# A change to a kernel

A Trainium2 kernel in Tile. Each change is traced through the code before it is run; then its result is given, and at the end why.

## The inputs

From the reference program:

~~~python
D_MODEL = 1024
BATCH = 1
SEQ = 256
DEPTH = 2
ATTN_HEADS = 8
ATTN_KV_HEADS = 2
ATTN_HEAD_DIM = D_MODEL // ATTN_HEADS
ATTN_WIDTH = ATTN_HEADS * ATTN_HEAD_DIM
ATTN_KV_WIDTH = ATTN_KV_HEADS * ATTN_HEAD_DIM
ATTN_ROT_DIM = ATTN_HEAD_DIM // 4
IDX_HEADS = 8
IDX_DIM = 64
IDX_ROT_DIM = IDX_DIM // 4
INDEX_TOPK = 256
Q_BLOCK = 128
ROPE_THETA = 500000.0
GDN_HEADS = 8
GDN_DK = 128
GDN_DV = 128
GDN_QK_WIDTH = GDN_HEADS * GDN_DK
GDN_WIDTH = GDN_HEADS * GDN_DV
GDN_QKV_WIDTH = 2 * GDN_QK_WIDTH + GDN_WIDTH
CONV_K = 4
CHUNK = 64
N_BRANCH = 2
NORM_EPS = 1e-6
IN_SPLITS = [
    ATTN_WIDTH,
    ATTN_KV_WIDTH,
    ATTN_KV_WIDTH,
    ATTN_WIDTH,
    IDX_HEADS * IDX_DIM,
    IDX_DIM,
    IDX_HEADS,
    GDN_QKV_WIDTH,
    GDN_WIDTH,
    GDN_HEADS,
    GDN_HEADS,
    N_BRANCH * D_MODEL,
]
IN_COLS = sum(IN_SPLITS)
IN_SPLIT_IDX = [sum(IN_SPLITS[:i + 1]) for i in range(len(IN_SPLITS) - 1)]
N_MIXERS = 4
HEADS_PER_GROUP = 4
NSA_HEADS = HEADS_PER_GROUP
def setup_inputs(seed=0):
    out = dict(first_inputs(seed))
    for name, value in second_inputs(seed + 1).items():
        if name != "x":
            out[name + "_2"] = value
    return out
def setup_inputs(seed=0):
    import zlib
    import numpy as np
    out = dict(_drawn_inputs(seed))
    spreads = {}
    factors = {'gdn_norm_gain': 2.714,
     'nsa_qk_gain_2': 4.113,
     'diff_qk_gain_2': 3.167,
     'gla_norm_2': 3.37,
     'hgrn_norm_2': 3.337,
     'ple_norm_2': 38.636,
     'diff_lambda_2': 4.219,
     'diff_norm_2': 5.619,
     'norm_ffn_2': 3.002}
    for name, (base, spread) in spreads.items():
        noise = np.random.default_rng([zlib.crc32(name.encode()), seed]).standard_normal(out[name].shape)
        drawn = base * np.exp(spread * noise) if base else spread * noise
        out[name] = __import__('jax').numpy.asarray(drawn.astype(out[name].dtype))
    for name, factor in factors.items():
        out[name] = (out[name] * factor).astype(out[name].dtype)
    return out
~~~

## The kernel

This version passes the check below. Parts that the changes do not touch are left out, as marked.

~~~python
import itertools
import math
from contextlib import ExitStack, contextmanager
import numpy as np
import concourse.bass as bass
import concourse.tile as tile
from concourse import mybir
F32 = mybir.dt.float32
F32R = mybir.dt.float32r
BF = mybir.dt.bfloat16
I32 = mybir.dt.int32
U32 = mybir.dt.uint32
# ... lines 13 to 15 left out
PSUM = bass.MemoryType.PSUM
T, D, P = 256, 1024, 128
KD = D // P
# ... lines 19 to 21 left out
def _consts():
# ... lines 23 to 30 left out
    groups = [
        [("ident", (k == m)), lv[8], lv[16], lv[32], lv[64], ("ntri", np.where(m <= k, 0.0, NEG))],
        [("freq", np.broadcast_to(np.concatenate([fa, fi])[None], (P, 24))), ("triu", (k <= m)), ("sl", (k > m)),
# ... lines 34 to 40 left out
    for g, parts in enumerate(groups):
        at = 0
# ... lines 43 to 45 left out
        out.append(np.concatenate([np.asarray(v).astype(np.float32) for _, v in parts], axis=1))
# ... lines 47 to 52 left out
def staggered(items, stages, lag=1):
    n = len(items)
    st = [None] * n
    for i in range(n + lag):
        if i < n:
            st[i] = stages[0](*items[i])
        if i >= lag:
            r = st[i - lag]
            for f in stages[1:]:
                r = f(r, *items[i - lag])
def interleave(*gens):
    gens = list(gens)
    while gens:
        for g in list(gens):
            if next(g, gens) is gens:
# ... lines 68 to 71 left out
def after(k, instructions):
    with ExitStack() as es:
        for i in instructions:
            es.enter_context(k.tc.issue_after(i.ins))
        yield
def raw_tile(k, shape, name="raw"):
    k.nraw += 1
    pool, tag = k.raws[k.nraw % len(k.raws)]
    return pool.tile(shape, F32, tag=tag, name=name)
def load_w(k, srcs, ncol, kb=KD, name="raw"):
    raw = raw_tile(k, [P, kb, ncol], name)
    c = 0
    for src in srcs if isinstance(srcs, (list, tuple)) else [srcs]:
        n = src.shape[1]
        with after(k, k.hold):
            k.last_load = k.nc.sync.dma_start(raw[:, :, c : c + n], src.rearrange("(k p) c -> p k c", p=P))
        c += n
    return raw
def split_tiles(k, shape, name):
    k.nspl += 1
    pool = k.spls[k.nspl % len(k.spls)]
    return pool.tile(shape, F32R, tag="wh", name=name + "hi"), pool.tile(shape, F32R, tag="wl", name=name + "lo")
def split(k, raw_view, shape, room=None):
    nc = k.nc
    if room:
        hi, lo = (room(shape) for _ in range(2))
# ... lines 98 to 108 left out
def loads(k, src, ncol, nk=KD, kload=4):
    for k0 in range(0, nk, kload):
        rows = slice(k0 * P, (k0 + kload) * P)
        yield load_w(k, [q[rows] for q in src] if isinstance(src, list) else src[rows], ncol, kload)
def chunks(k, src, ncol, nk=KD, kload=4, ksub=2, room=None, nroom=4, raws=None):
    for k0, raw in zip(range(0, nk, kload), raws or loads(k, src, ncol, nk, kload)):
        for k1 in range(0, kload, ksub):
            if room and (k0 + k1) // ksub < nroom:
                with after(k, k.last_T):
                    w = zip(*[split(k, raw[:, k1 + j, :], [P, ncol], room) for j in range(ksub)])
            else:
                w = [[t[:, j, :] for j in range(ksub)]
                     for t in split(k, raw[:, k1 : k1 + ksub, :], [P, ksub, ncol])]
            yield k0 + k1, list(w)
def ahead(k, src, ncol, n=2):
    g = chunks(k, src, ncol)
    return itertools.chain([next(g) for _ in range(n)], g)
def proj_tok(k, src, ncol, hl, evac, kload=4, ksub=2, pre=None, lag=1, room=None, nroom=4):
    nc = k.nc
    hi, lo = hl
    nk = hi.shape[1]
    ps = [k.pmm.tile([P, 512], F32, tag="mm", name=f"pt{tt}")[:, :ncol] for tt in range(2)]
    def go(tt, k0, w):
        sl = slice(tt * P, (tt + 1) * P)
        for j in range(ksub):
            kk = k0 + j
            k.last_mm = mm3(nc, ps[tt], hi[:, kk, sl], lo[:, kk, sl], w[0][j], w[1][j], kk == 0, kk == nk - 1)
    late = []
    for c in pre or chunks(k, src, ncol, nk, kload, ksub, room, nroom):
        go(0, *c)
        late.append(c)
        if len(late) > lag:
            go(1, *late.pop(0))
    evac(0, ps[0])
    for c in late:
        go(1, *c)
    evac(1, ps[1])
def mm_ch(nc, o, wh, wl, hi, lo, sl=slice(0, T)):
    for kk in range(KD):
        r = mm3(nc, o[:, sl], wh[:, kk, :], wl[:, kk, :], hi[:, kk, sl], lo[:, kk, sl], kk == 0, kk == KD - 1)
    return r
def proj_ch_steps(k, src, ncol, hl, evac, lw=256):
    nc = k.nc
    hi, lo = hl
    for l0 in range(0, ncol, lw):
        n = min(lw, ncol - l0)
        raw = load_w(k, src[:, l0 : l0 + n], n)
        ps = k.pmm.tile([P, 512], F32, tag="mm", name="pc")
        done = []
        for c0 in range(0, n, P):
            w = min(P, n - c0)
            wh, wl = split(k, raw[:, :, c0 : c0 + w], [P, KD, w])
# ... lines 161 to 165 left out
        yield
# ... lines 167 to 173 left out
def sumsq(k, ss, tt, j, x, junk):
    k.nc.scalar.activation(junk, x, AF.Square, scale=D**-0.5, accum_out=ss[:, tt, j : j + 1])
# ... lines 176 to 181 left out
def next_gain(k):
    if k.gains:
        k.gain = k.nrm.tile([P, D], F32, tag="gain", name="gain", bufs=1)
        k.nc.sync.dma_start(k.gain, k.gains.pop(0).partition_broadcast(P))
def tile_T(k, hl, src, tt, qs=(0, 1)):
    nc = k.nc
    hi, lo = hl
    sl = slice(tt * P, (tt + 1) * P)
    for q in qs:
        pool, tag, bufs = ((k.pmm, "mm", None), (k.pmx, "gd", 2))[tt]
# ... lines 192 to 195 left out
        h = hi[:, 4 * q : 4 * q + 4, sl]
        act = nc.scalar.copy(h, pt)
        dve = nc.vector.tensor_sub(lo[:, 4 * q : 4 * q + 4, sl], pt, h)
        k.last_T = k.last_T[-2:] + [act, dve]
def new_T(k):
    return [k.xt.tile([P, KD, T], F32R, tag="x" + n, name="x" + n) for n in "hl"]
def norm_T(k, xn=None, between=None, n=2):
    nc = k.nc
    hl = new_T(k)
    if xn is None:
        xn = k.wraw.tile([P, 2, D], F32, tag="raw", name="xn")
    for tt in range(2):
        r = rms(k, k.ss, tt)
        for h in halves(D):
            nc.vector.scalar_tensor_tensor(xn[:, tt, h], k.x[:, tt, h], r, k.gain[:, h], op0=ALU.mult, op1=ALU.mult)
        with ExitStack() as es:
            if between and tt:
                next(between)
                es.enter_context(k.tc.issue_after(k.last_mm.ins))
            tile_T(k, hl, xn[:, tt], tt)
    if between and n > 1:
        with k.tc.issue_after(k.last_mm.ins):
            interleave(between)
    next_gain(k)
    return hl
def gain_T(k, xn):
    nc = k.nc
    hl = new_T(k)
    for tt in range(2):
        for q, h in enumerate(halves(D)):
            nc.vector.tensor_tensor(xn[:, tt, h], k.x[:, tt, h], k.gain[:, h], op=ALU.mult)
            tile_T(k, hl, xn[:, tt], tt, (q,))
# ... lines 228 to 234 stand in the diff
def final_norm_T(k, ss1, ss3):
    nc = k.nc
    hl = new_T(k)
    xn = k.wraw.tile([P, 2, D], F32, tag="raw", name="xn")
    r1s = []
    for tt in range(2):
        r1 = rms(k, ss1, tt)
        q = k.nrm.tile([P, 1], F32, tag="fq", name="fq")
        nc.vector.tensor_mul(q, r1, r1)
        s3 = k.nrm.tile([P, 1], F32, tag="fs", name="fs")
        nc.vector.tensor_add(s3, ss3[:, tt, 0:1], ss3[:, tt, 1:2])
        nc.vector.scalar_tensor_tensor(s3, s3, q, k.eps, op0=ALU.mult, op1=ALU.add)
        r2 = k.nrm.tile([P, 1], F32, tag="nr", name="nr", bufs=4)
        k.last_pool = powm(k, r2, s3, -0.5)
        nc.vector.tensor_mul(r2, r2, r1)
        for h in halves(D):
            nc.vector.scalar_tensor_tensor(xn[:, tt, h], k.x[:, tt, h], r2, k.gain[:, h], op0=ALU.mult, op1=ALU.mult)
        tile_T(k, hl, xn[:, tt], tt)
        r1s.append(r1)
    with k.tc.issue_after(k.last_pool.ins):
        for tt in range(2):
# ... lines 256 to 267 left out
def setup(k, a):
# ... lines 269 to 271 left out
    k.x = cp.tile([P, 2, D], F32, name="x")
    for tt in range(2):
        for h in halves(D):
# ... lines 275 to 289 left out
    for tt in range(2):
        for j, h in enumerate(halves(D)):
            sumsq(k, k.ss, tt, j, k.x[:, tt, h], k.pmm.tile([P, 512], F32, tag="mm", name="junk"))
    k.pk = [packed(k, a, 0)]
def packed(k, a, l):
    nc = k.nc
    raw = k.nrm.tile([P, P], F32, tag="pkraw", name="pkraw", bufs=1)
    nc.sync.dma_start(raw[0:96], a["conv_w"][l].rearrange("k (b c) -> (k b) c", c=P))
    pt = k.pmm.tile([P, 512], F32, tag="mm", name="pkt")[:, :96]
    nc.tensor.transpose(pt, raw[:96], k.ident[:96, :96])
# ... lines 300 to 312 left out
def rope_setup(k, a):
    nc = k.nc
    cp = k.const
    with k.tc.tile_pool(name="rope", bufs=1) as sp:
# ... lines 317 to 321 left out
        for tt in range(2):
# ... lines 323 to 332 left out
        rest = 2 * math.pi
        sh = 8
        pieces = []
        for _ in range(3):
            c = math.floor(rest * 2.0**sh) / 2.0**sh
            pieces.append(c)
            rest -= c
            sh += 11
        pieces.append(rest)
# ... lines 342 to 368 left out
def block1_layer(k, a, l, hl, pre):
# ... lines 370 to 372 left out
    sm, big, un, one = k.b1pools
    if True:
        def bigt(name):
            return big.tile([P, 2048], F32, tag="big", name=name)
        def pst(name):
            return k.pmx.tile([P, 512], F32, tag="mx", bufs=3, name=name)
        def gdt(name):
            return k.pmx.tile([P, 512], F32, tag="gd", name=name)
# ... lines 381 to 390 left out
        proj_tok(k, None, 512, hl, ev_qi, pre=pre)
# ... lines 392 to 425 left out
        def conv(cb, ps):
# ... lines 427 to 432 left out
            th = sm.tile([P, T], F32, tag="w1", name="th", bufs=6)
            nc.scalar.activation(th, acc, AF.Tanh, scale=0.5)
            return acc, th
        def silu2(out, acc, th):
            nc.vector.scalar_tensor_tensor(out, th, 1.0, acc, op0=ALU.add, op1=ALU.mult)
        def ev_qk(kind, dst):
            def ev(cb, ps):
                h = cb
                acc, th = conv(cb + (8 if kind == "k" else 0), ps)
                silu2(dst[:, h, :], acc, th)
                sq = sm.tile([P, T], F32, tag="w1", name="sq", bufs=6)
                nc.gpsimd.tensor_tensor(sq, dst[:, h, :], dst[:, h, :], op=ALU.mult)
                for tt in range(2):
                    nc.tensor.matmul(rss[kind][:, tt, h : h + 1], sq[:, tt * P : (tt + 1) * P], k.ones,
                                     start=True, stop=True)
            return ev
        def conv_steps(c0, ev):
            return proj_ch_steps(k, w[:, c0 : c0 + 1024], 1024, hl, ev)
# ... lines 451 to 467 left out
        for tt in range(2):
# ... lines 469 to 498 left out
        nc.tensor.matmul(gp[:, 16:24], c["sl"], g[:, 0, :], start=True, stop=True)
# ... lines 500 to 519 left out
        def inverse(tt, U):
            sl = slice(tt * P, (tt + 1) * P)
# ... lines 522 to 533 left out
            yield
            for u in U:
                kkp = v4(gdt("kk"))
                u.at = un.tile(bc, F32, tag="at", name="at")
                for h, hh in enumerate(u.hs):
                    nc.tensor.matmul(kkp[:, h, :], kc[:, hh, sl], kc[:, hh, sl], start=True, stop=True)
# ... lines 540 to 549 left out
            yield
# ... lines 551 to 564 left out
            yield
# ... lines 566 to 571 left out
            for s in (8, 16):
                ev = lambda ap: ap.rearrange("p h (b two s) -> p h b two s", two=2, s=s)
                cv = lambda ap: ap.rearrange("p h (b s) -> p h b s", s=s)
                yield
                for u in U:
# ... lines 577 to 579 left out
                    nc.gpsimd.memset(ev(u.V)[:, :, :, 1, :], 0.0)
                yield
                for u in U:
# ... lines 583 to 586 left out
                    nc.scalar.copy(cv(u.X), ev(xp)[:, :, :, 0, :])
                yield
                for u in U:
# ... lines 590 to 592 left out
                    nc.scalar.copy(ev(u.V)[:, :, :, 0, :], cv(vp))
                yield
                for u in U:
# ... lines 596 to 599 left out
                    yo4 = ev(u.Y)[:, :, :, 1, :]
                    nc.vector.tensor_sub(yo4, yo4, cv(up))
            for s in (32, 64):
                prs = [(slice(b, b + s), slice(b + s, b + 2 * s)) for b in range(0, P, 2 * s)]
                yield
                for u in U:
                    xp = v4(gdt("xp"))
                    u.X = un.tile([P, 4, 64], F32, tag="X", name="X")
                    for ev_, _ in prs:
                        for h in range(4):
                            nc.tensor.matmul(xp[ev_, h, :s], u.Y[ev_, h, ev_], k.ident[ev_, ev_], start=True, stop=True)
                    for ev_, _ in prs:
                        nc.scalar.copy(u.X[ev_, :, :s], xp[ev_, :, :s])
                yield
                for u in U:
# ... lines 615 to 619 left out
                    for _, od_ in prs:
                        nc.scalar.copy(u.V[od_, :, :s], vp[od_, :, :s])
                yield
# ... lines 623 to 630 left out
            yield
        def outputs(tt, U):
            sl = slice(tt * P, (tt + 1) * P)
            col = lambda t_, hh: t_[:, tt * 8 + hh : tt * 8 + hh + 1]
            for u in U:
                kqp = v4(gdt("kq"))
                for h, hh in enumerate(u.hs):
                    nc.tensor.matmul(kqp[:, h, :], kc[:, hh, sl], qc[:, hh, sl], start=True, stop=True)
                nc.vector.tensor_tensor(u.d, u.d, kqp, op=ALU.mult)
            yield
            for u in U:
                if tt == 1:
                    ks = v4(gdt("ks"))
                    ng = un.tile(bc, F32, tag="C", name="ng")
                    for h, hh in enumerate(u.hs):
                        nc.tensor.matmul(ks[:, h, :], kc[:, hh, sl], St[:, hh, :], start=True, stop=True)
# ... lines 647 to 650 left out
            yield
# ... lines 652 to 658 left out
            yield
# ... lines 660 to 665 left out
            yield
# ... lines 667 to 672 left out
            yield
            for u in U:
                if tt == 1:
# ... lines 676 to 678 left out
                    for h, hh in enumerate(u.hs):
                        nc.tensor.matmul(qs[:, h, :], qc[:, hh, sl], St[:, hh, :], start=True, stop=True)
# ... lines 681 to 683 left out
            yield
        U = [units(), units()]
        interleave(inverse(0, U[0]))
        def ev_v(cb, ps):
            acc, th = conv(cb + 16, ps)
            silu2(th, acc, th)
            pt = pst("vtp")
            for tt in range(2):
                nc.tensor.transpose(pt[:, tt * P : (tt + 1) * P], th[:, tt * P : (tt + 1) * P], k.ident)
# ... lines 693 to 695 left out
        def ev_z(b, j):
            def ev(tt, ps):
                th = sm.tile([P, 512], F32, tag="w2", name="gth", bufs=2)
                nc.scalar.activation(th, ps, AF.Tanh, scale=0.5)
                o = G[b][:, tt, j * 512 : (j + 1) * 512]
                nc.vector.scalar_tensor_tensor(o, th, 1.0, ps, op0=ALU.add, op1=ALU.mult)
                if b == 0:
                    v = oaf[:, tt, j * 512 : (j + 1) * 512]
                    nc.gpsimd.tensor_tensor(v, v, o, op=ALU.mult)
            return ev
        def ev_g(b, j):
            def ev(tt, ps):
                th = sm.tile([P, 512], F32, tag="w2", name="gth", bufs=2)
                nc.scalar.activation(th, ps, AF.Tanh, scale=0.5)
                o = (oaf if b == 0 else k.x)[:, tt, j * 512 : (j + 1) * 512]
                nc.vector.scalar_tensor_tensor(o, th, 1.0, o, op0=ALU.add, op1=ALU.mult)
                if b == 1:
                    v = o.rearrange("p (h d) -> p h d", h=4)
                    nc.gpsimd.tensor_tensor(v, v, k.gng[l][:, None, :].to_broadcast([P, 4, P]), op=ALU.mult)
            return ev
        def gate(b, j):
            proj_tok(k, w[:, 7256 + b * 1024 + j * 512 : 7256 + b * 1024 + (j + 1) * 512], 512, hl, ev_g(b, j))
        def zed(b, j):
            c0 = (1536, 6216)[b] + j * 512
            proj_tok(k, w[:, c0 : c0 + 512], 512, hl, ev_z(b, j))
        G = [None, k.x]
        other = [(zed, 0), (zed, 1), (gate, 0), (gate, 1)]
        for i, _ in enumerate(itertools.chain(conv_steps(3144, ev_qk("q", qc)), conv_steps(5192, ev_v))):
# ... lines 724 to 740 left out
        for tt in range(2):
# ... lines 742 to 760 left out
            for _ in range(8):
# ... lines 762 to 773 left out
        def ev_qa(hg):
            def ev(tt, ps):
                qt = sm.tile([P, 512], F32, tag="w2", name="qa", bufs=2)
                nc.scalar.copy(qt, ps)
                rope(k, nc.gpsimd, sm, qt, 4, P, 16, tt, 0)
                pt = pst("qat")
                for m in range(4):
                    nc.tensor.transpose(pt[:, m * P : (m + 1) * P], qt[:, m * P : (m + 1) * P], k.ident)
                nc.scalar.copy(qaT[:, hg * 4 : hg * 4 + 4, tt * P : (tt + 1) * P],
                               pt.rearrange("p (m t) -> p m t", m=4))
            return ev
# ... lines 785 to 793 left out
        proj_tok(k, w[:, 1024:1536], 512, hl, ev_kv)
        for hg in range(2):
            proj_tok(k, w[:, hg * 512 : (hg + 1) * 512], 512, hl, ev_qa(hg))
        oa = bigt("oa").rearrange("p (t h d) -> p t h d", t=2, h=8)
        sc = P**-0.5
        def at_a(tt, hp):
# ... lines 800 to 806 left out
            mx = sm.tile([P, 2], F32, tag="mx", name="mx", bufs=3)
            nc.vector.tensor_reduce(mx, lp[:, :, :S], axis=AX.X, op=ALU.max)
            nc.vector.tensor_scalar(mx, mx, -sc, None, op0=ALU.mult)
            su = sm.tile([P, 2], F32, tag="su", name="su", bufs=3)
            pr = sm.tile([P, 2, T], F32, tag="p2", name="pr", bufs=3)
            for j in range(2):
                nc.scalar.activation(pr[:, j, :S], lp[:, j, :S], AF.Exp, scale=sc, bias=mx[:, j : j + 1],
# ... lines 814 to 845 left out
        if l == 1:
            fg = bigt("fg")[:, :D]
            nc.sync.dma_start(fg, a["final_gain"].partition_broadcast(P))
        k.after = k.last_split
        ml = [big.tile([P, KD, T], F32R, tag="big", name="m" + n) for n in "hl"]
        wo = a["w_out"][l]
        pre = ahead(k, wo[:, :512], 512)
        left = iter([(un, t) for t in ("d", "at", "C", "V", "Y", "ut", "d") for _ in range(2)] + [(sm, "w2")] * 2)
        def room(shape):
            pool, tag = next(left)
# ... lines 856 to 876 left out
        def ev_o(j):
            def ev(tt, ps):
                js = slice(j * 512, (j + 1) * 512)
                o = k.x[:, tt, js]
                if l == 0:
                    nc.vector.tensor_add(o, xr[:, tt, js], ps)
                    sumsq(k, ss1, tt, j, o, ps)
                else:
                    r = xr[:, tt, js]
                    nc.vector.tensor_add(r, r, ps)
                    sumsq(k, ss1, tt, j, r, ps)
                    nc.vector.tensor_mul(o, r, fg[:, js])
                    sumsq(k, k.ss, tt, j, o, ps)
            return ev
        proj_tok(k, None, 512, ml, ev_o(0), pre=pre)
        proj_tok(k, wo[:, 512:], 512, ml, ev_o(1), lag=4, room=room)
        if l == 0:
            pre = qi_ahead(k, a, 1)
            hl = norm_T(k)
            nc.gpsimd.dma_start(k.xd[1], k.x)
            return hl, pre
        pre = dqk_ahead(k, a, 0)
        return final_norm_T(k, ss1, k.ss), pre
def setup_b1(k, a, es):
    nc = k.nc
    xs = es.enter_context(k.tc.tile_pool(name="xdram", bufs=1, space=bass.MemoryType.DRAM))
    k.xd = [a["x"].rearrange("o (t p) d -> p (o t) d", p=P), xs.tile([P, 2, D], F32, name="xd")]
# ... lines 904 to 911 left out
def open_pools(k, es, raw_bufs=4, spl_bufs=3):
    tc = k.tc
    k.const = es.enter_context(tc.tile_pool(name="const", bufs=1))
    k.pmm = es.enter_context(tc.tile_pool(name="pmm", bufs=3, space=PSUM))
    k.pmx = es.enter_context(tc.tile_pool(name="pmx", bufs=2, space=PSUM))
    k.wraw = es.enter_context(tc.tile_pool(name="wraw", bufs=raw_bufs))
    k.wspl = es.enter_context(tc.tile_pool(name="wspl", bufs=spl_bufs))
    k.xt = es.enter_context(tc.tile_pool(name="xt", bufs=1))
    k.nrm = es.enter_context(tc.tile_pool(name="nrm", bufs=2))
    k.nsplit = 0
    k.spls = [k.wspl]
    k.nspl = -1
    k.nraw = 0
    k.last_T = []
    k.hold = []
    k.raws = [(k.wraw, "raw")]
# ... lines 928 to 943 left out
        r.on = cp.tile([P, 3, 64], F32, name=f"on{l}")
# ... lines 945 to 956 left out
def prepare_b2(k):
    nc = k.nc
    cp = k.const
    pt = k.pmm.tile([P, 512], F32, tag="mm", name="pct")[:, :70]
# ... lines 961 to 964 left out
    mx = cp.tile([P, 2], F32, name="lbm")
    ee = cp.tile([P, 4], F32, name="lbe")
    nc.vector.tensor_tensor(mx, lb[:, 0:2], lb[:, 2:4], op=ALU.max)
    for i in range(2):
        nc.vector.tensor_sub(ee[:, 2 * i : 2 * i + 2], lb[:, 2 * i : 2 * i + 2], mx)
    nc.scalar.activation(ee, ee, AF.Exp)
    nc.vector.tensor_add(mx, ee[:, 0:2], ee[:, 2:4])
    nc.vector.reciprocal(mx, mx)
    for i in range(2):
        nc.vector.tensor_mul(ee[:, 2 * i : 2 * i + 2], ee[:, 2 * i : 2 * i + 2], mx)
# ... lines 975 to 977 left out
    nc.vector.tensor_add(mx, ee[:, 0:2], ee[:, 2:4])
    nc.vector.tensor_sub(k.lb[:, 2:4], mx, ee[:, 0:2])
# ... lines 980 to 1000 left out
def block2_mixers(k, a, l, hl, pre):
# ... lines 1002 to 1006 left out
    with ExitStack() as es:
        sm = es.enter_context(tc.tile_pool(name=f"b2s{l}", bufs=2))
        one = es.enter_context(tc.tile_pool(name=f"b2o{l}", bufs=1))
        def pst(name):
            return k.pmx.tile([P, 512], F32, tag="mx", bufs=3, name=name)
        def gdt(name):
            return k.pmx.tile([P, 512], F32, tag="gd", name=name)
# ... lines 1014 to 1017 left out
        mix = one.tile([P, 2, D], F32, name="mix")
# ... lines 1019 to 1041 left out
        proj_tok(k, None, 512, hl, ev_dqk, pre=pre)
        if l == 0:
            with after(k, k.last_T):
# ... lines 1045 to 1054 left out
        proj_tok(k, w[:, 0:512], 512, hl, ev_n)
        proj_tok(k, [w[:, 512:652], w[:, 1164:1420]], 396, hl, ev_nd)
        nr = one.tile([P, 2, 6], F32, name="nr")
        for tt in range(2):
# ... lines 1059 to 1070 left out
        for tt in range(2):
# ... lines 1072 to 1084 left out
            sl = slice(tt * P, (tt + 1) * P)
            nc.scalar.copy(qT[:, :, sl], pt[:, :256].rearrange("p (m t) -> p m t", m=2))
            nc.scalar.copy(kTs[:, sl], pt[:, 256:384])
            nc.scalar.copy(kTw[:, sl], pt[:, 384:512])
# ... lines 1089 to 1092 left out
        def compressed():
# ... lines 1094 to 1105 left out
            BT = [n2("BT").rearrange("p (m n) -> p m n", m=16) for _ in range(2)]
# ... lines 1107 to 1119 left out
            yield
            for j in range(2):
                hp = gdt("hp")[:, :256]
                raws = [load_w(k, a["nsa_cmp_w1_2"][l, j, q * 1024 : (q + 1) * 1024, :], 256) for q in range(2)]
                for m in range(16):
                    nc.tensor.matmul(hp[32 * (m % 4) : 32 * (m % 4) + 32], BT[j][:, m], raws[m // 8][:, m % 8, :],
# ... lines 1126 to 1128 left out
                yield
# ... lines 1130 to 1132 left out
                th = n2("cth")[:, :32].rearrange("p (b n) -> p b n", b=2)
                nc.scalar.activation(th, ht, AF.Tanh, scale=0.5)
                nc.vector.scalar_tensor_tensor(th, th, 1.0, ht, op0=ALU.add, op1=ALU.mult)
                nc.vector.tensor_scalar(hid[:, j], th[:, :, :15], 0.5, None, op0=ALU.mult)
                yield
# ... lines 1138 to 1158 left out
            yield
# ... lines 1160 to 1164 left out
            yield
# ... lines 1166 to 1182 left out
            yield
# ... lines 1184 to 1196 left out
            yield
# ... lines 1198 to 1203 left out
        def softmax_map(lp, S, n, sc, name):
            mx = sm.tile([P, n], F32, tag="mx", name="mx", bufs=8)
            nc.vector.tensor_reduce(mx, lp, axis=AX.X, op=ALU.max)
            nc.vector.tensor_scalar(mx, mx, -sc, None, op0=ALU.mult)
            su = sm.tile([P, n], F32, tag="su", name="su", bufs=12)
            pr = n2(name).rearrange("p (n s) -> p n s", n=n)
            for j in range(n):
                nc.scalar.activation(pr[:, j, :S], lp[:, j, :], AF.Exp, scale=sc, bias=mx[:, j : j + 1],
# ... lines 1212 to 1221 left out
        def nsa_a(kind, tt, m):
            S = P * (tt + 1)
            sl = slice(tt * P, (tt + 1) * P)
            lps = [pst(f"nl{j}").rearrange("p (n s) -> p n s", n=2) for j in range(2)]
            for n, kT in enumerate((kTs, kTw)):
                for j in range(2):
                    rows = slice(64 * j, 64 * j + 64)
                    nc.tensor.matmul(lps[j][:, n, :S], qT[rows, m, sl], kT[rows, :S], start=True, stop=False)
# ... lines 1230 to 1253 left out
        def diff_a(kind, tt, par):
            S = P * (tt + 1)
            sl = slice(tt * P, (tt + 1) * P)
            lps = [pst(f"dl{cc}").rearrange("p (n s) -> p n s", n=2) for cc in range(2)]
            for n in range(2):
                for cc in range(2):
                    rows = slice(32 * (2 * par + cc), 32 * (2 * par + cc) + 32)
                    nc.tensor.matmul(lps[cc][:, n, :S], dT[rows, n, sl], dT[rows, 2 + n, :S], start=True, stop=False)
# ... lines 1262 to 1297 left out
        next(comp)
# ... lines 1299 to 1331 left out
        proj_tok(k, w[:, 1676:1948], 272, hl, ev_vr, kload=4, ksub=4)
        pt = k.pmm.tile([P, 512], F32, tag="mm", name="glt")
        for tt in range(2):
# ... lines 1335 to 1339 left out
        gp = k.pmm.tile([P, 512], F32, tag="mm", name="gp")[:, :T]
# ... lines 1341 to 1350 left out
        last, tc.cur_priority = tc.cur_priority, first
        for _ in comp:
            pass
        first, tc.cur_priority = tc.cur_priority, last
# ... lines 1355 to 1362 left out
        for tt in range(2):
            sl = slice(tt * P, (tt + 1) * P)
            nc.tensor.matmul(dgp[:, tt, 0:4], pgk[:, 0, sl], c["bd32"], start=True, stop=True)
            for cb in range(2):
                nc.tensor.matmul(dgp[:, tt, 4 + 2 * cb : 6 + 2 * cb], pgk[:, 1 + cb, sl], c["bd64"],
# ... lines 1368 to 1370 left out
        for tt in range(2):
# ... lines 1372 to 1383 left out
        for i, s in enumerate(LEVELS):
# ... lines 1385 to 1410 left out
            for tt in range(2):
                sl = slice(tt * P, (tt + 1) * P)
                hs = slice(tt * 64, (tt + 1) * 64)
                nc.tensor.matmul(pg[:, tt], Kt[:, 0, sl], Qg[:, :, hs], start=True, stop=True)
                for cb in range(2):
                    nc.tensor.matmul(ph[:, tt, 2 * cb : 2 * cb + 2], Kt[:, 1 + cb, sl], Qh[:, cb, :, hs],
# ... lines 1417 to 1430 left out
        last = lambda n: b4[:, :, n, 63:64].to_broadcast([P, 3, 64])
        nc.vector.tensor_tensor(E4[:, :, 1, :], last(1), b4[:, :, 1, :], op=ALU.subtract)
        nc.vector.tensor_tensor(E4[:, :, 0, :], last(0), b4[:, :, 0, :], op=ALU.subtract)
        nc.vector.tensor_tensor(E4[:, :, 0, :], E4[:, :, 0, :], last(1), op=ALU.add)
        nc.vector.tensor_copy(E4[:, :, 2, :], b4[:, :, 2, :])
        nc.vector.tensor_tensor(E4[:, :, 3, :], b4[:, :, 3, :], last(2), op=ALU.add)
# ... lines 1437 to 1449 left out
        last, tc.cur_priority = tc.cur_priority, first
# ... lines 1451 to 1455 left out
        tc.cur_priority = last
        def silu2(out, ps, n):
            th = w2("sth")[:, :n]
            nc.scalar.activation(th, ps, AF.Tanh, scale=0.5)
            nc.vector.scalar_tensor_tensor(out, th, 1.0, ps, op0=ALU.add, op1=ALU.mult)
# ... lines 1461 to 1463 left out
        proj_tok(k, w[:, 1948:2204], 256, hl, lambda tt, ps: silu2(og[:, tt, 0, :], ps, 256), kload=8, ksub=4)
        proj_tok(k, w[:, 2716:3228], 512, hl, ev_rio)
# ... lines 1466 to 1468 left out
        pre = ahead(k, wo[:, :512], 512)
        for tt in range(2):
# ... lines 1471 to 1490 left out
        def ev_o(j):
            def ev(tt, ps):
                o = k.x[:, tt, j * 512 : (j + 1) * 512]
                nc.vector.tensor_add(o, o, ps)
                sumsq(k, k.ss, tt, j, o, ps)
            return ev
        proj_tok(k, None, 512, ml, ev_o(0), pre=pre)
        raws = list(loads(k, wo[:, 512:], 512))
        setup = ple_setup(k, a, l)
        next(setup)
        left = iter([t[:, h] for t in (k.lvl.tile([P, n], F32R, tag=tag, name="left")
                                       for tag, n in (("AT", 2 * D), ("qbg", D), ("qbh", D)))
                     for h in halves(t.shape[1])])
        def room(shape):
            t = next(left, None)
            if t is None:
# ... lines 1507 to 1511 left out
        proj_tok(k, None, 512, ml, ev_o(1), lag=4, pre=chunks(k, None, 512, room=room, raws=raws))
# ... lines 1513 to 1516 left out
def ple_setup(k, a, l):
    nc = k.nc
    pr = raw_tile(k, [P, 2, 256], "ple_p")
    nc.sync.dma_start(pr, a["p_2"][l, 0].rearrange("(t p) d -> p t d", p=P))
    raw = load_w(k, a["ple_w_proj_2"][l], D, 2)
    k.ple_load = k.last_load
    ph = k.wspl.tile([P, 2, T], F32R, tag="wh", name="ple_h")
    pl = k.wspl.tile([P, 2, T], F32R, tag="wl", name="ple_l")
    pt = k.pmm.tile([P, 512], F32, tag="mm", name="plet").rearrange("p (a b) -> p a b", a=2)
    for j in range(2):
        for tt in range(2):
            nc.tensor.transpose(pt[:, j, tt * P : (tt + 1) * P], pr[:, tt, j * P : (j + 1) * P], k.ident)
    nc.scalar.copy(ph, pt)
    nc.vector.tensor_sub(pl, pt, ph)
    gp, k.gp_every = k.gp_every, 1
    ws = [[[t[:, i, :] for i in range(2)] for t in split(k, raw[:, :, h], [P, 2, 512])] for h in halves(D)]
    k.gp_every = gp
    def ev(h):
        return lambda tt, ps: nc.scalar.activation(k.pp[:, tt, h], ps, AF.Copy, scale=0.5)
    for h, w in zip(halves(D), ws):
        yield
# ... lines 1538 to 1549 stand in the diff
        def f(tt, ps):
            th = sm.tile([P, 512], F32, tag="h", name="pth")
            nc.scalar.activation(th, ps, AF.Tanh, scale=rs[tt])
# ... lines 1553 to 1567 stand in the diff
        k.pp = one.tile([P, 2, D], F32, name="ple_pp")
        wg, wu, wd = a["ffn_w_gate_2"][0], a["ffn_w_up_2"][0], a["ffn_w_down_2"][0]
        def room(shape):
            return sm.tile(shape, F32R, tag="room", name="wr", bufs=16)
        def down(tt, fb, hh, hl_, ds):
            ts = slice(tt * P, (tt + 1) * P)
            for j in range(2):
                k.last_mm = mm3(nc, acc[tt][j], hh[:, ts], hl_[:, ts], *ds[j], fb == 0, fb == F // P - 1)
        NF = F // P
        prev = []
        for f0 in range(0, F, 256):
            rg = load_w(k, wg[:, f0 : f0 + 256], 256)
            ru = load_w(k, wu[:, f0 : f0 + 256], 256)
            if f0 == 0:
                pre = [split(k, r[:, :, :P], [P, KD, P]) for r in (rg, ru)]
                hi, lo = norm_T(k, between=setup)
                acc = [[k.pmx.tile([P, 512], F32, tag=("mx", "gd")[tt], bufs=(3, 2)[tt], name=f"fa{tt}{j}")
                        for j in range(2)] for tt in range(2)]
            rd = load_w(k, wd[f0 : f0 + 256, :], D, 2)
            for b in range(2):
                cs = slice(b * P, (b + 1) * P)
                gu = k.pmm.tile([P, 512], F32, tag="mm", name="gu")
                for i, r in enumerate((rg, ru)):
                    ws = split(k, r[:, :, cs], [P, KD, P]) if f0 or b else pre[i]
                    mm_ch(nc, gu[:, i * T : (i + 1) * T], *ws, hi, lo)
                th = sm.tile([P, T], F32, tag="fth", name="fth", bufs=3)
                nc.scalar.activation(th, gu[:, :T], AF.Tanh, scale=0.5)
                nc.vector.scalar_tensor_tensor(th, th, 1.0, gu[:, :T], op0=ALU.add, op1=ALU.mult)
                nc.vector.scalar_tensor_tensor(th, th, 0.5, gu[:, T:], op0=ALU.mult, op1=ALU.mult)
                hh = sm.tile([P, T], F32R, tag="fh", name="hh", bufs=3)
                hl_ = sm.tile([P, T], F32R, tag="fl", name="hl", bufs=3)
                nc.scalar.copy(hh, th)
                nc.gpsimd.tensor_sub(hl_, th, hh)
                fb = f0 // P + b
                prev.append((fb, hh, hl_, rd[:, b, :]))
                if 0 < fb < NF - 2 or fb == NF - 1:
                    pb, ph, pl, dw = prev.pop(0)
                    dh, dl = split(k, dw, [P, D])
                    for tt in range(2):
                        down(tt, pb, ph, pl, [(dh[:, h], dl[:, h]) for h in halves(D)])
        new_ss(k)
        last = [(fb, hh, hl_, [split(k, dw[:, h], [P, 512], room) for h in halves(D)]) for fb, hh, hl_, dw in prev]
        for tt in range(2):
            with tc.issue_after(k.last_mm.ins):
                for q in last:
# ... lines 1613 to 1617 left out
        ple(k, a, l, sm, ple_ahead(k, a, l), room)
        pre = dqk_ahead(k, a, 1)
        return norm_T(k), pre
def moe(k, a, l, setup):
    nc, tc = k.nc, k.tc
    c = k.c
    with (
        tc.tile_pool(name="mo", bufs=2) as sm,
        tc.tile_pool(name="mo1", bufs=1) as tok,
        tc.tile_pool(name="mo2", bufs=1) as one,
        tc.tile_pool(name="wraw2", bufs=5) as k.wraw2,
        tc.tile_pool(name="wspl2", bufs=2) as wspl2,
    ):
        k.const = one
        ch = tok.tile([P, 2, D], F32R, tag="xh", name="ch")
        cl = tok.tile([P, 2, D], F32R, tag="xl", name="cl")
        load_consts(k, a, "cst3")
        k.pp = one.tile([P, 2, D], F32, name="ple_pp")
        xn = k.wraw.tile([P, 2, D], F32, tag="raw", name="xn")
        rw = k.nrm.tile([P, KD, 12], F32, tag="pk0", name="rw", bufs=1)[:, :, :8]
        nc.scalar.dma_start(rw, a["moe_router_2"][0].rearrange("(k p) c -> p k c", p=P))
        rs = k.nrm.tile([P, 2, KD, 8], F32R, tag="pkraw", name="rs", bufs=1)
        rh, rl = rs[:, 0], rs[:, 1]
        nc.scalar.copy(rh, rw)
        nc.vector.tensor_sub(rl, rw, rh)
        hi, lo = norm_T(k, xn, setup, 1)
        mxt = lambda name: k.pmx.tile([P, 512], F32, tag="mx", bufs=3, name=name)
        with after(k, k.last_T):
            for tt in range(2):
                nc.scalar.copy(ch[:, tt], xn[:, tt])
                (nc.vector if tt else nc.gpsimd).tensor_sub(cl[:, tt], xn[:, tt], ch[:, tt])
# ... lines 1649 to 1656 left out
        for tt in range(2):
# ... lines 1658 to 1661 left out
        i8 = one.tile([P, 2, 8], U32, name="i8")
        i8f = one.tile([P, 2, 8], F32, name="i8f")
        s1 = one.tile([P, 2, 8], F32, name="sel1")
        s2 = one.tile([P, 2, 8], F32, name="sel2")
        sel = one.tile([P, 2, 8], F32, name="sel")
        for tt in range(2):
            nc.vector.max(m8[:, tt], lg[:, tt])
            nc.vector.max_index(i8[:, tt], m8[:, tt], lg[:, tt])
            nc.vector.tensor_copy(i8f[:, tt], i8[:, tt])
            nc.vector.tensor_scalar(s1[:, tt], io8, i8f[:, tt, 0:1], None, op0=ALU.is_equal)
            nc.vector.tensor_scalar(s2[:, tt], io8, i8f[:, tt, 1:2], None, op0=ALU.is_equal)
            nc.vector.tensor_add(sel[:, tt], s1[:, tt], s2[:, tt])
        pp_ = mxt("pos")[:, :16]
        nc.tensor.matmul(pp_, c["su"], sel.rearrange("p t e -> p (t e)"), start=True, stop=False)
        nc.tensor.matmul(pp_[:, 8:16], onesm, sel[:, 0], start=False, stop=True)
        pos = one.tile([P, 2, 8], F32, name="pos")
        nc.vector.tensor_copy(pos, pp_.rearrange("p (t e) -> p t e", t=2))
        k.raws = [(k.wraw2, "raw")] * 5 + [(k.wraw, "raw")] * 4 + [(k.xt, "xh"), (k.xt, "xl")]
        k.nraw = -1
        k.spls = [k.wspl] * 3 + [wspl2] * 2
        k.nspl = -1
        k.xt = tok
        wt = one.tile([P, 2, 2], F32, name="wt")
        cmb = one.tile([P, 2, 8], F32, name="cmb")
        nc.vector.tensor_tensor(wt[:, :, 1], m8[:, :, 1], m8[:, :, 0], op=ALU.subtract)
        nc.scalar.activation(wt[:, :, 1], wt[:, :, 1], AF.Exp)
        nc.vector.tensor_scalar(wt[:, :, 0], wt[:, :, 1], 1.0, None, op0=ALU.add)
        nc.vector.reciprocal(wt[:, :, 0], wt[:, :, 0])
        nc.vector.tensor_mul(wt[:, :, 1], wt[:, :, 1], wt[:, :, 0])
        for tt in range(2):
            nc.vector.tensor_scalar(cmb[:, tt], s1[:, tt], wt[:, tt, 0:1], None, op0=ALU.mult)
            nc.vector.scalar_tensor_tensor(cmb[:, tt], s2[:, tt], wt[:, tt, 1:2], cmb[:, tt],
                                           op0=ALU.mult, op1=ALU.add)
        wg, wu, wd = a["moe_w_gate_2"][0], a["moe_w_up_2"][0], a["moe_w_down_2"][0]
        def gather(e, base):
            oh = sm.tile([P, 2, 2, P], F32R, tag="oh", name="oh", bufs=1)
            io = c["iota"][:, base : base + P]
            at = lambda v, tt, i: v[:, tt, e + i : e + i + 1]
            for i in range(2):
                for tt in range(2):
                    k.last_dve = nc.vector.tensor_scalar(oh[:, tt, i], io, at(pos, tt, i), at(sel, tt, i),
                                                         op0=ALU.is_equal, op1=ALU.mult)
            xg = [sm.tile([P, KD, 2, P], F32R, tag=f"xg{i}", name=f"xg{i}", bufs=1) for i in range(2)]
            for i, src in enumerate((ch, cl)):
                for q in range(4):
                    ps = k.pmx.tile([P, 512], F32, tag="mx", bufs=3, name="gat").rearrange("p (b s) -> p b s", b=2)
# ... lines 1708 to 1715 left out
            for i in range(2):
                ow = sm.tile([P, 2, P], F32, tag="ow", name="ow", bufs=1)
                pt = k.pmx.tile([P, 512], F32, tag="mx", bufs=3, name="owt")[:, :T]
# ... lines 1719 to 1728 left out
        def gate_up(e, f0, xg, done):
            gu = []
            for nm, wm in (("g", wg), ("u", wu)):
                ps = k.pmm.tile([P, 512], F32, tag="mm", name="m" + nm)
                for k0 in range(0, KD, 4):
                    raw = load_w(k, wm[e, k0 * P : (k0 + 4) * P, f0 : f0 + 512], 512, 4)
                    for k1 in range(0, 4, 2):
                        with after(k, router):
                            wh, wl = split(k, raw[:, k1 : k1 + 2], [P, 2, 512])
# ... lines 1738 to 1748 left out
        def transp(h):
            pt = k.pmx.tile([P, 512], F32, tag="mx", bufs=3, name="hT").rearrange("p (b s) -> p b s", b=4)
# ... lines 1751 to 1753 left out
            hl_ = sm.tile([P, 4, P], F32R, tag="hl", name="hl")
# ... lines 1755 to 1757 left out
        def down(e, f0, h2, st):
            if f0 == 0:
                st.acc = [k.pmx.tile([P, 512], F32, tag="gd", name=f"ya{j}") for j in range(2)]
            for b0 in range(0, 4, 2):
                raw = load_w(k, wd[e, f0 + b0 * P : f0 + (b0 + 2) * P, :], D, 2)
                for b in range(2):
                    dh, dl = split(k, raw[:, b], [P, D])
                    ft = (f0 // P) + b0 + b
                    for j in range(2):
                        js = slice(j * 512, (j + 1) * 512)
                        mm3(nc, st.acc[j], h2[0][:, b0 + b], h2[1][:, b0 + b], dh[:, js], dl[:, js],
                            ft == 0, ft == F // P - 1)
            if f0 + 512 < F:
                return
            ws, st.ohT = st.back
            st.y = yh, yl = split_tiles(k, [P, D], "y")
            for j in range(2):
                js = slice(j * 512, (j + 1) * 512)
                nc.scalar.activation(yh[:, js], st.acc[j], AF.Copy, scale=ws)
                nc.vector.scalar_tensor_tensor(yl[:, js], st.acc[j], ws, yh[:, js], op0=ALU.mult, op1=ALU.subtract)
        def scatter(e, st):
# ... lines 1779 to 1790 stand in the diff
            nxt = gather(0, base)
            if base == 0:
                router.append(k.last_dve)
            prev = done = None
            for e, f0 in steps:
                if f0 == 0:
                    st = K()
                    st.xg, st.back = nxt[e % 2]
                h = gate_up(e, f0, st.xg, done)
                done = None
                router.clear()
                if f0 == 1024:
                    k.hold = []
                if f0 == F - 512 and e % 2 and e < 7:
                    nxt = gather(e + 1, base)
                if base == 0 and (e, f0) == (0, 1024):
                    counts()
                if prev:
                    down(*prev)
                    if f0 == 0:
                        done = e - 1, prev[3]
                prev = (e, f0, transp(h), st)
            down(*prev)
            scatter(e, st)
        def counts():
            ptot = mxt("ptot")[:1, :8]
            for tt in range(2):
                nc.tensor.matmul(ptot, k.ones, sel[:, tt], start=tt == 0, stop=tt == 1)
            cnt = one.tile([1, 1], F32, name="cnt")
            cnti = one.tile([1, 1], I32, name="cnti")
            nc.vector.tensor_reduce(cnt, ptot, axis=AX.X, op=ALU.max)
            nc.vector.tensor_copy(cnti, cnt)
            k.ntok = nc.values_load(cnti[0:1, 0:1], min_val=0, max_val=T)
        new_ss(k)
# ... lines 1825 to 1843 stand in the diff
        'gla_norm_2', 'hgrn_lb_logits_2', 'hgrn_norm_2', 'norm_ffn_2', 'ffn_w_gate_2', 'ffn_w_up_2', 'ffn_w_down_2',
        'moe_router_2', 'moe_w_gate_2', 'moe_w_up_2', 'moe_w_down_2', 'ple_norm_2', 'ple_w_gate_2', 'ple_w_proj_2']
def program(tc, a, out):
    with ExitStack() as es:
        k = K()
        k.nc, k.tc = tc.nc, tc
        open_pools(k, es)
        a = dict(a, out=out)
        setup(k, a)
        cp = k.const
        with k.tc.tile_pool(name="const1", bufs=1) as k.const:
            load_consts(k, a, "cst1")
            rope_setup(k, a)
            pre = qi_ahead(k, a, 0)
            hl = norm_T(k)
            setup_b1(k, a, es)
            with ExitStack() as e1:
                k.b1pools = [e1.enter_context(tc.tile_pool(name="b1" + n, bufs=b))
                             for n, b in (("s", 2), ("b", 6), ("u", 2), ("o", 1))]
                for l in range(2):
                    hl, pre = block1_layer(k, a, l, hl, pre)
        k.const = cp
        with ExitStack() as e2:
            setup_b2(k, a, e2)
            hl, pre = ffn_dense(k, a, 0, block2_mixers(k, a, 0, hl, pre))
            ple1 = block2_mixers(k, a, 1, hl, pre)
        k.const = cp
        moe(k, a, 1, ple1)
def kernel(**inputs):
# ... lines 1873 to 1876 left out
    for name in _INS + list(CONSTS):
# ... lines 1878 to 1880 left out
    out = nc.dram_tensor("out", (1, T, D), F32, kind="ExternalOutput").ap()
# ... lines 1882 to 1885 left out
~~~

## The check

Each version is built for the chip and then run in the instruction-level simulator with its race detector on. The run must end, and the outputs must be finite and agree with the reference within bounds. A version can fail by a data race, a semaphore race, a deadlock, NaN or inf, wrong values, a read of memory that it has not written, or a refusal by the build. The simulator fills memory that was never written with NaN and refuses most reads of bytes that still belong to an earlier tile. Tile gives a tile its slot at its first write; tiles of one tag take their slots in the order in which the code first writes them, while other ready work may be reordered; a deadlock over slots is found when the kernel is built. The race detector takes semaphore waits and drains, with what follows from them, as order. Queue order serves between TensorE's matmuls and transposes, except in the row-tile case below; on another engine it does not order a compute instruction's write after an earlier compute instruction's read, whatever the distance. It also counts as data races, when nothing orders them, two engines on one PSUM bank and 32-partition quadrant, reads included; two matmuls from different row tiles of one tiling mode into one bank and quadrant; and two Pool instructions in which different Q7 cores both read or both write the same 16 partitions, the cores being counted from each operand's start partition. A wait on an engine's compute instruction covers its earlier compute instructions. Most reads of SBUF or PSUM bytes last written under another tensor's name are refused, padding included.

## Change 1, to the kernel above

~~~diff
--- before.py
+++ after.py
@@ -228,7 +228,7 @@
     rs = []
     for tt in range(2):
         r = rms(k, k.ss, tt)
-        nc.vector.tensor_scalar(r, r, 0.5, None, op0=ALU.mult)
+        nc.gpsimd.tensor_scalar(r, r, 0.5, 0.0, op0=ALU.mult, op1=ALU.add)
         rs.append(r)
     next_gain(k)
     return hl, rs
@@ -1538,12 +1538,10 @@
         proj_tok(k, None, 512, (ph, pl), ev(h), pre=[(0, w)])
 def ple_ahead(k, a, l):
     return ahead(k, a["ple_w_gate_2"][l][:, :512], 512)
-def ple(k, a, l, sm, pre, room=None, raws=None, xn=None):
+def ple(k, a, l, sm, pre, room=None, ot=None):
     nc = k.nc
     wg = a["ple_w_gate_2"][l]
-    if xn is None:
-        xn = k.wraw.tile([P, 2, D], F32, tag="raw", name="xn")
-    hl, rs = gain_T(k, xn)
+    hl, rs = gain_T(k, k.wraw.tile([P, 2, D], F32, tag="raw", name="xn"))
     if l == 0:
         new_ss(k)
     def ev(j):
@@ -1553,15 +1551,25 @@
             sl = slice(j * 512, (j + 1) * 512)
             nc.vector.scalar_tensor_tensor(th, th, 1.0, k.pp[:, tt, sl], op0=ALU.add, op1=ALU.mult)
             o = k.x[:, tt, sl]
-            nc.vector.tensor_add(o, o, th)
-            if l == 0:
+            if ot is None:
+                nc.vector.tensor_add(o, o, th)
                 sumsq(k, k.ss, tt, j, o, ps)
             else:
-                nc.sync.dma_start(a["out"][0, tt * P : (tt + 1) * P, sl], o)
+                nc.vector.tensor_add(ot[:, tt, sl], o, th)
+                nc.sync.dma_start(a["out"][0, tt * P : (tt + 1) * P, sl], ot[:, tt, sl])
         return f
-    proj_tok(k, None, 512, hl, ev(0), pre=pre)
-    proj_tok(k, wg[:, 512:], 512, hl, ev(1), lag=1 if room is None else 4, room=room,
-             pre=raws and chunks(k, None, 512, raws=raws))
+    def later(g):
+        while True:
+            with after(k, k.last_T if ot is not None else []):
+                c = next(g, None)
+            if c is None:
+                return
+            yield c
+    proj_tok(k, None, 512, hl, ev(0), pre=later(pre))
+    if room is None:
+        proj_tok(k, None, 512, hl, ev(1), pre=later(chunks(k, wg[:, 512:], 512)))
+    else:
+        proj_tok(k, wg[:, 512:], 512, hl, ev(1), lag=4, room=room)
 def ffn_dense(k, a, l, setup):
     nc, tc = k.nc, k.tc
     with tc.tile_pool(name="ff", bufs=2) as sm, tc.tile_pool(name="ff1", bufs=1) as one:
@@ -1779,12 +1787,16 @@
             for tt in range(2):
                 for j in range(2):
                     js = slice(j * 512, (j + 1) * 512)
-                    ps = k.pmx.tile([P, 512], F32, tag="mx", bufs=3, name="sc")
+                    if e == 7 and tt and j:
+                        ps = k.pmm.tile([P, 512], F32, tag="mm", name="sc")
+                    else:
+                        ps = k.pmx.tile([P, 512], F32, tag="mx", bufs=3, name="sc")
                     for i, y in enumerate(st.y):
                         nc.tensor.matmul(ps, st.ohT[:, tt * P : (tt + 1) * P], y[:, js], start=i == 0, stop=i == 1)
                     o = k.x[:, tt, js]
-                    nc.vector.tensor_add(o, o, ps)
+                    add = nc.vector.tensor_add(o, o, ps)
                     if e == 7:
+                        k.last_x = [add]
                         sumsq(k, k.ss, tt, j, o, ps)
         def experts(base):
             steps = [(e, f0) for e in range(8) for f0 in range(0, F, 512)]
@@ -1825,19 +1837,17 @@
         router = []
         k.hold = [k.ple_load]
         experts(0)
-        k.raws = [(k.wraw, "raw")]
-        k.spls = [wspl2]
-        raws = list(loads(k, a["ple_w_gate_2"][l][:, :512], 512))
-        raws2 = list(loads(k, a["ple_w_gate_2"][l][:, 512:], 512))
-        pre = chunks(k, None, 512, raws=raws)
-        pre = itertools.chain([next(pre) for _ in range(2)], pre)
-        k.raws = [(k.wraw2, "raw")] * 5
-        k.spls = [k.wspl]
+        def rest(ot):
+            with after(k, k.last_x):
+                pre = ple_ahead(k, a, l)
+            ple(k, a, l, sm, pre, ot=ot)
+        ot = k.wraw2.tile([P, 2, D], F32, tag="raw", name="ot")
+        k.raws = k.raws[5:]
+        k.nraw = -1
+        rest(ot)
         with tc.If(k.ntok > P):
             experts(P)
-        k.spls = [k.wspl] * 3 + [wspl2] * 2
-        k.nspl = -1
-        ple(k, a, l, sm, pre, raws=raws2, xn=k.wraw2.tile([P, 2, D], F32, tag="raw", name="xn"))
+            rest(ot)
 _INS = ['x', 'positions', 'norm_gain', 'w_in', 'conv_w', 'a_log', 'dt_bias', 'gdn_norm_gain', 'idx_k_gain', 'w_out',
         'final_gain', 'p_2', 'norm_attn_2', 'w_in_2', 'w_out_2', 'nsa_cmp_pos_2', 'nsa_cmp_w1_2', 'nsa_cmp_w2_2',
         'nsa_qk_gain_2', 'diff_qk_gain_2', 'diff_lambda_2', 'diff_norm_2', 'gla_w_gate2_2', 'gla_b_gate_2',
~~~

### Trace

**Step 1. The hunks.**
- `@@ -228`: the halving of `r` in `gain_T` moves from VectorE to GpSimd, with `op1=ALU.add` of 0.0. It touches one [128,1] tile per `tt`.
- `@@ -1538`: `ple` loses `raws` and `xn` and gains `ot`; `xn` always comes from `k.wraw`, tag "raw".
- `@@ -1553`: with `ot`, the sum goes to `ot[:, tt, sl]` and is stored from there; `k.x` is no longer overwritten. A wrapper `later` puts `issue_after` edges on the splits.
- `@@ -1779`: for `e == 7 and tt and j` the scatter's PSUM tile comes from `k.pmm`, tag "mm"; `k.last_x` records the add.
- `@@ -1825`: the final `ple` runs once before the `If` on `k.ntok > P`, and again inside it after `experts(P)`. `ot` takes a `wraw2` slot, `k.raws` is cut to its tail, and the `k.spls` juggling goes.

**Step 2. Is the GpSimd halving legal?** `r` is a [P,1] SBUF tile from `rms`, out of the `nrm` pool as `final_norm_T`'s "nr" tile suggests. GpSimd may read and write SBUF. The value is `r*0.5 + 0.0`, which equals the old one. Input and output start at the same partition, so each core touches only its own 16 partitions. The later reader is ScalarE through `scale=rs[tt]`, a dependency Tile turns into a semaphore. This closes.

**Step 3. The PSUM change in scatter.** For e=7, tt=1, j=1 the tile is [128,512] fp32, one 2 KiB bank, from "mm", which has 3 buffers. Its users are two matmuls, the add and `sumsq` writing junk into `ps`; then it is released. The "mm" tiles of `gate_up` written earlier have their consumers earlier, in `gate_up` itself. No tile written earlier waits for this one. Closed.

**Step 4. The result path.** `nc.vector.tensor_add(ot[:, tt, sl], o, th)` writes 512 columns for each of tt=0,1 and j=0,1, so the four pieces cover [128,2,1024]. Each piece is stored right after it is written. In the second run each piece is rewritten. That write must follow the first store's read of `ot`, which Tile tracks on the tile. The second store to the same rows of `out` therefore follows the first store's completion. No DRAM race appears from this.

**Step 5. Values of the two runs.** With `ot`, `k.x` keeps the sum of expert outputs after the first `ple`. `experts(P)` then adds the contributions of tokens with positions 128 and up, and its e=7 scatter rewrites `k.ss` through `accum_out`. `rms` is called again in the second `gain_T`. `k.pp` is only read. `next_gain` pops only `if k.gains`; for the second run to be right that list must be empty at this point. The list's length is in left-out lines, but the old code too called `next_gain` at the kernel's end, after the last use. This gives no finding.

**Step 6. The raw slots.** `k.raws` was 5 entries of `wraw2`, 4 of `wraw`, then `(k.xt, "xh")` and `(k.xt, "xl")`, evaluated before `k.xt = tok`. So those last two are the outer `xt` pool. `k.raws[5:]` keeps 4 `wraw` entries and these two; `k.nraw = -1` makes the first load index 0. `ot` is [P,2,D], 8 KiB, and stays live in one `wraw2` slot. Later raw loads no longer rotate through `wraw2`, so nothing queues behind `ot`. Closed.

**Step 7. Where do `hl` of the first `ple` go?** `gain_T` calls `new_T(k)`, which is `k.xt.tile([P, KD, T], F32R, tag="x" + n, ...)` for n in "h", "l". At this point `k.xt = tok` has run, and no printed line sets it back. `tok` is `tc.tile_pool(name="mo1", bufs=1)`. So the tiles carry tags "xh" and "xl" in a pool with a single slot per tag.

Who holds those slots? `ch = tok.tile([P, 2, D], F32R, tag="xh", name="ch")` and `cl = tok.tile([P, 2, D], F32R, tag="xl", name="cl")`. Both are 2048 elements per partition, the same as `[P, 8, 256]`; they share one slot per tag.

When is `ch` last read? `gather` has `for i, src in enumerate((ch, cl))`; the body that uses `src` is partly left out, but the loop exists to gather the token rows from them by `oh`. `experts(base)` begins with `nxt = gather(0, base)` and calls `gather(e + 1, base)` after odd experts.

**Step 8. Order before and after.** In the old code `experts(0)`, then the `If` with `experts(P)`, then `ple`. All readers of `ch` and `cl` came before the first write of `hl`; the slots passed on properly. In the new code the order is:
1. `experts(0)` reads `ch`, `cl`.
2. `rest(ot)`: `gain_T` writes `hl` into "xh" and "xl" of `tok`.
3. `If`: `experts(P)` reads `ch`, `cl` again.
4. `rest(ot)` in the `If`: `hl` again.

A tile's release depends on all its accessors, those in the `If` included. So the first `hl` write, the copy in `tile_T`, needs the release of `ch`, which needs the gathers of item 3.

**Step 9. Can the scheduler run the `If` first?** The `If` is scheduled as one unit. Inside it, scatter writes `k.x` with `nc.vector.tensor_add(o, o, ps)`. That must follow the first `ple`'s reads of `k.x`: the multiplications in `gain_T` and the adds into `ot`. The adds into `ot` need `th`, which needs the projection's matmuls, which need `hl`. The second `ple` also rewrites `ot` after the first store. So the `If` waits for `hl`, and `hl` waits for the `If`. The cycle does not depend on whether `k.ntok` exceeds 128 at run time, since both branches are traced at build.

**Step 10. Remaining places.** `later` enters `issue_after` around `next(g)`, with `k.last_T` set by `gain_T` just before the loop consumes it; order on the same engine is consistent. `k.last_x` exists after `experts(0)`, whose e=7 scatter ran. Tile `xn` in `wraw` is freed after its transposes. No second fault ranks before the slot cycle.

**Step 11. Weighing.** The single-slot reuse of "xh"/"xl" by the early `ple`, while `experts(P)` still needs `ch` and `cl`, is certain on every schedule and is met while the kernel is built. If the builder instead gave the slot away, `gather` would read another tile's bytes, but release after all accessors points to the deadlock. The forecast is a deadlock over slots found at build.

Verdict before the run: it deadlocks (chance of passing: 5 in 100).

### Result

The version deadlocked.

~~~text
DeadlockException: Deadlock detected!
Tile xh_22737 (needed by I-22745, InstTensorCopy from kernel.py::197) is waiting for a slot of tag 'xh' (without tag= or offset=, a tile's tag is its name) of pool 'mo1' (bufs=1); all of that tag's slots are held by ch_13818.
If the tiles on a line above must be live at the same time, raise bufs= for their tag or give some of them another tag.
  line 1892, in kernel: with tile.TileContext(nc, schedule_with_timeline_sim=True) as tc:
~~~

## Trying a fix

Steps 7 to 9 found this. xh_22737 is the first ple's hi tile, its first write the copy at line 197; ch_13818 holds the one xh slot of mo1 for experts(P). Giving hl two wraw2 slots ends the wait, for the xl and cl pair too.

~~~diff
--- before.py
+++ after.py
@@ -219,7 +219,7 @@
     next_gain(k)
     return hl
-def gain_T(k, xn):
+def gain_T(k, xn, hl=None):
     nc = k.nc
-    hl = new_T(k)
+    hl = hl or new_T(k)
     for tt in range(2):
         for q, h in enumerate(halves(D)):
@@ -1542,5 +1542,8 @@
     nc = k.nc
     wg = a["ple_w_gate_2"][l]
-    hl, rs = gain_T(k, k.wraw.tile([P, 2, D], F32, tag="raw", name="xn"))
+    hl = None
+    if ot is not None:
+        hl = [k.wraw2.tile([P, KD, T], F32R, tag="raw", name="x" + n) for n in "hl"]
+    hl, rs = gain_T(k, k.wraw.tile([P, 2, D], F32, tag="raw", name="xn"), hl)
     if l == 0:
         new_ss(k)
~~~

Both hl tiles are 8 KiB per partition, as is ot, so three of the five wraw2 slots serve and SBUF does not grow. Loads no longer use wraw2 after k.raws[5:], so these tiles wait only for the finished raw tiles of experts(0), and ch and cl keep their slots. The risk is a fault the deadlock hid, in the stores to out, the issue_after edges or the second ple inside the If. A pass is likelier than not. Chance of passing: 77 in 100.

The patched version passed the check.

The pass confirms that moving `hl` off the single-slot tags ends the deadlock, on a run of the check and not on a chip. It does not show whether the `If` body ran. The patch cures the fault for the check and gives up no part of the change. Each of the two `ple` calls in `moe` takes two `wraw2` tiles for `hl`; "three of the five" counts `ot` and the first call alone.

## Why change 1 failed

The deciding rule is Tile's: a tile's slot is released only after all its accessors, including those in a later `If`, and that `If` is scheduled as a unit. Before the change the same single-slot pool served `ple` safely, because the only `ple` in `moe` came after the `If`, when every reader of the gathered rows had already been traced ahead of it.

On a chip. The build stops while the instructions are being ordered, so no program exists and nothing reaches a chip.

The trace in hindsight. The forecast was right. Steps 7 to 9 decided it: one slot per tag, `ch` still read by `experts(P)`, and the `k.x` dependency that stops the `If` from going first.

Step 9 is false in "both branches are traced at build": the printed `tc.If` has one body and no `Else`; the cycle needs only that body.

Step 5 rested on the left-out length of `k.gains`, step 8 partly on the left-out gather body. The message settles that `ch` was the holder. The patched version's pass agrees with step 10 that no second fault was hiding, as far as the check reaches. It leaves the length of `k.gains` open if the `If` body was not run.

To carry over. When a call is moved or copied to a place before a block that still reads old tiles, list every tile it allocates, with its current pool and tag. Check whether all slots of a tag that it needs are held by tiles that the later block reads, while that block must itself wait for the call.
